# A change to a kernel

A Trainium2 kernel in raw Bass. Each change is traced through the code before it is run; then its result is given, and at the end why.

## The inputs

From the reference program:

~~~python
D_MODEL = 1024
BATCH = 1
SEQ = 1024
DEPTH = 1
DEC_BATCH = 1
DEC_SEQ = 64
PAST_LEN = 512
CHUNK = 64
HEAD_DIM = 64
A_HEADS = 8
A_KV = 2
IDX_HEADS = 4
IDX_DIM = 64
TOPK_MAX = 256
Q_BLOCK = 128
B_HEADS = 8
B_KV = 2
WINDOW = 128
W_CHUNKS = WINDOW // CHUNK
A_WIDTH = A_HEADS * HEAD_DIM
B_WIDTH = B_HEADS * HEAD_DIM
N_BUCKETS = 32
MAX_DISTANCE = 1024
EPS = 1e-6
NEG = -1e30
COL_NAMES = ('a_q', 'a_k', 'a_v', 'a_z', 'i_q', 'i_k', 'i_w', 'b_q', 'b_k', 'b_v', 'b_z', 'g_a', 'g_b')
COL_SIZES = (A_WIDTH, A_KV * HEAD_DIM, A_KV * HEAD_DIM, A_WIDTH, IDX_HEADS * IDX_DIM, IDX_DIM, IDX_HEADS,
             B_WIDTH, B_KV * HEAD_DIM, B_KV * HEAD_DIM, B_WIDTH, D_MODEL, D_MODEL)
IN_WIDTH = sum(COL_SIZES)
kernel_name = 'hybrid_dsa_swa_stream_step'
_drawn_inputs = setup_inputs
def setup_inputs(seed: int = 0) -> dict:
    key = jax.random.key(seed)
    ks = jax.random.split(key, 22)
    f32 = jnp.float32
    def nrm(k, shape, s=1.0):
        return s * jax.random.normal(k, shape, f32)
    wc = min(WINDOW, PAST_LEN)
    return {
        'x_prompt': nrm(ks[0], (BATCH, SEQ, D_MODEL)),
        'x_sample': nrm(ks[1], (DEC_BATCH, DEC_SEQ, D_MODEL)),
        'cache_a_k': nrm(ks[2], (DEPTH, DEC_BATCH, PAST_LEN, A_KV, HEAD_DIM)),
        'cache_a_v': nrm(ks[3], (DEPTH, DEC_BATCH, PAST_LEN, A_KV, HEAD_DIM)),
        'cache_a_ik': nrm(ks[4], (DEPTH, DEC_BATCH, PAST_LEN, IDX_DIM)),
        'cache_b_k': nrm(ks[5], (DEPTH, DEC_BATCH, wc, B_KV, HEAD_DIM)),
        'cache_b_v': nrm(ks[6], (DEPTH, DEC_BATCH, wc, B_KV, HEAD_DIM)),
        'c_prompt': nrm(ks[7], (BATCH, D_MODEL)),
        'c_sample': nrm(ks[8], (DEC_BATCH, D_MODEL)),
        'norm_g': 1.0 + nrm(ks[9], (DEPTH, D_MODEL), 0.05),
        'w_ada': nrm(ks[10], (DEPTH, D_MODEL, 3 * D_MODEL), 0.5 * D_MODEL ** -0.5),
        'b_ada': nrm(ks[11], (DEPTH, 3 * D_MODEL), 0.01),
        'w_in': nrm(ks[12], (DEPTH, D_MODEL, IN_WIDTH), D_MODEL ** -0.5),
        'a_q_norm': 1.0 + nrm(ks[13], (DEPTH, HEAD_DIM), 0.05),
        'a_k_norm': 1.0 + nrm(ks[14], (DEPTH, HEAD_DIM), 0.05),
        'b_q_norm': 1.0 + nrm(ks[15], (DEPTH, HEAD_DIM), 0.05),
        'b_k_norm': 1.0 + nrm(ks[16], (DEPTH, HEAD_DIM), 0.05),
        'b_sinks': nrm(ks[17], (DEPTH, B_HEADS)),
        'rel_bias': nrm(ks[18], (N_BUCKETS, A_HEADS + B_HEADS), 0.5),
        'w_oa': nrm(ks[19], (DEPTH, A_WIDTH, D_MODEL), A_WIDTH ** -0.5),
        'w_ob': nrm(ks[20], (DEPTH, B_WIDTH, D_MODEL), B_WIDTH ** -0.5),
        'w_out': nrm(ks[21], (DEPTH, D_MODEL, D_MODEL), D_MODEL ** -0.5),
    }
def setup_inputs(seed=0):
    import zlib
    import numpy as np
    out = dict(_drawn_inputs(seed))
    spreads = {}
    factors = {'cache_a_k': 5.068,
     'cache_a_v': 3.998,
     'cache_a_ik': 4.492,
     'b_ada': 4.099,
     'a_q_norm': 8.0,
     'b_q_norm': 43.38,
     'b_sinks': 64.0,
     'rel_bias': 6.302}
    for name, (base, spread) in spreads.items():
        noise = np.random.default_rng([zlib.crc32(name.encode()), seed]).standard_normal(out[name].shape)
        drawn = base * np.exp(spread * noise) if base else spread * noise
        out[name] = jnp.asarray(drawn.astype(out[name].dtype))
    for name, factor in factors.items():
        out[name] = (out[name] * factor).astype(out[name].dtype)
    return out
~~~

## The kernel

This version passes the check below. Parts that the changes do not touch are left out, as marked.

~~~python
import concourse.bass as bass
from concourse import mybir
from contextlib import ExitStack
F32 = mybir.dt.float32
F32R = mybir.dt.float32r
BF16 = mybir.dt.bfloat16
I32 = mybir.dt.int32
ALU = mybir.AluOpType
ACT = mybir.ActivationFunctionType
AX = mybir.AxisListType
D = 1024
KD = D // 128
SEQ, DEC, PAST, WIN = 1024, 64, 512, 128
TOK = SEQ + DEC
NT = SEQ // 128 + 1
SAMPLE = NT - 1
HD = 64
CHUNK = 64
IDX_W = 4 * HD + HD + 4
NAT_W = 1536
CW = 512
GROUPS = [(0, 384), (384, 384), (768, 320)]
# ... lines 23 to 28 left out
def rows_of(t):
    return DEC if t == SAMPLE else 128
# ... lines 31 to 34 left out
def build_program(nc, t):
    ctx = ExitStack()
    with ctx:
        def at(name, shape, dt, offset):
            return nc.alloc_sbuf_tensor_at(name, shape, dt, offset=SBUF0 + offset)
        def sem(name):
            return ctx.enter_context(nc.semaphore(name))
        PS = ctx.enter_context(nc.psum_tensor("PS", [128, 8, 512], F32))
        def bank(b):
            return PS[:, b, :]
        HH = at("HH", [128, KD, TOK], F32R, 0)
        HL = at("HL", [128, KD, TOK], F32R, 34816)
        WB = 69632
        WH = [at(f"WH{i}", [128, KD, CW], F32R, WB + 32768 * i) for i in range(2)]
        WL = [at(f"WL{i}", [128, KD, CW], F32R, WB + 32768 * i + 16384) for i in range(2)]
        RAW = at("RAW", [128, 4, CW], F32, WB + 65536)
        XB = WB + 65536 + 8192
        XT = at("XT", [128, KD, TOK], F32, XB)
        IQT = at("IQT", [128, 4, TOK], F32R, XB)
        IKT = at("IKT", [128, 2, SEQ], F32R, XB + 17408)
        IKTS = at("IKTS", [128, 2, PAST + DEC], F32R, XB + 25600)
# ... lines 56 to 62 left out
        MASK = at("MASK", [128, 5184], BF16, XB + 24448)
        SCB = XB + 34816
# ... lines 65 to 87 left out
        IDF = small("IDF", [128, 128])
        IDR = small("IDR", [128, 128], F32R)
        IDB = small("IDB", [128, 128], BF16)
        GAM = small("GAM", [128, 4, HD])
# ... lines 92 to 109 left out
        NM = small("NM", [128, 2, 8])
        DEN = small("DEN", [128, 2, 8])
# ... lines 112 to 121 left out
        RYQ = at("RYQ", [128, NT * 20], F32, XB + 23552)
# ... lines 123 to 150 stand in the diff
        ATX = at("ATX", [128, 4, DEC], F32, SCB + 16384)
        RDX = at("RDX", [128, 4, 128], F32, 67584)
# ... lines 153 to 166 stand in the diff
        GT = at("GT", [128, 3, 2, 384], F32, XB + 16384)
        TM = at("TM", [128, 2, 3, 384], F32, XB + 25600)
# ... lines 169 to 187 left out
        snat = nc.dram_tensor("snat", [TOK, NAT_W], F32).ap()
# ... lines 189 to 191 left out
        btad = nc.dram_tensor("btad", [128, 8, 1024], F32).ap()
        btbd = nc.dram_tensor("btbd", [128, 8, 256], F32).ap()
# ... lines 194 to 231 left out
        lo_done = sem("lo_done")
# ... lines 233 to 250 left out
        kva_in = sem("kva_in")
        kvb_in = sem("kvb_in")
        kvc_in = sem("kvc_in")
        rest_in = sem("rest_in")
# ... lines 255 to 270 stand in the diff
        tr_pe = sem("tr_pe")
        tev_dve = sem("tev_dve")
        tev_act = sem("tev_act")
# ... lines 274 to 305 left out
        for tt in range(2, NT):
            SOFF[tt] = o
            o += keys_of(tt)
        MOFF = {}
        o = 0
        for tt in range(NT):
            MOFF[tt] = o
            o += keys_of(tt)
        PARTS = [(0, 128), (128, 512), (512, TOK)]
        SQ_ACT = (1, 3, 4, 5, 6, 7)
        HORDER = [(f, part) for f in range(2) for part in range(3)]
        W_HI = {4: 8, 5: 12}
        GK = KD + 1
        def tcols(tt):
            return slice(128 * tt, 128 * tt + rows_of(tt))
        CHUNKS = [("idx", 0, IDX_W)]
# ... lines 322 to 324 left out
        NCH = len(CHUNKS)
        PIECES = []
# ... lines 327 to 331 left out
        NP = len(PIECES)
# ... lines 333 to 353 left out
        HEADS = [4 * (i % 2) + i // 2 for i in range(8)]
        SPAIRS = [0, 2, 1, 3]
        UNITS = [(tt, br, h) for tt in range(NT) for br in range(2) for h in (SPAIRS if tt == SAMPLE else HEADS)]
        NU = len(UNITS)
        U8 = 16 * SAMPLE
        GEND = [max(u for u, x in enumerate(UNITS) if x[:2] == (g // 2, g % 2)) + 1 for g in range(2 * NT)]
        AZ = [(0, 0), (0, 1), (1, 0), (1, 1), (2, 0), (2, 1)]
# ... lines 361 to 363 left out
        def unit_keys(u):
            tt, br, _ = UNITS[u]
            return keys_b(tt) if br else keys_of(tt)
        def paired(u):
            return unit_keys(u) <= 256
# ... lines 369 to 374 stand in the diff
            return (max([v for v in range(u) if PSLOT[v] == PSLOT[u] - 3]) // 2 + 1) if PSLOT[u] >= 3 else 0
# ... lines 376 to 379 left out
        TP = {s: [] for s in range(S0, S1)}
        for s in range(S0, S1):
            if 0 <= s - 3 < NU and not paired(s - 3):
                for j in range((unit_keys(s - 3) + 511) // 512):
                    TP[s].append(("P", s - 3, j))
# ... lines 385 to 406 stand in the diff
# ... lines 407 to 410 left out
        def prep(s, after):
# ... lines 412 to 427 stand in the diff
                eng.wait_ge(tev_dve, v)
# ... lines 429 to 435 stand in the diff
            q = TIDX[x]
            eng.wait_ge(tr_pe, q + 1)
            src = bank(4 + q % 3).rearrange("p (b n) -> p b n", b=4)
            if x[0] == "P":
# ... lines 440 to 452 left out
                else:
                    if full:
# ... lines 455 to 467 stand in the diff
                eng.wait_ge(att_done, g + 1)
                dst = ats(g)
                if g // 2 == SAMPLE:
# ... lines 471 to 490 stand in the diff
            link(nc.vector.tensor_scalar(i, v.bitcast(I32), 1, None, ALU.arith_shift_right))
            link(nc.vector.tensor_scalar(i, i, -1.0, float(0x5F3759DF), ALU.mult, ALU.add))
# ... lines 493 to 511 left out
        def _(sp):
# ... lines 513 to 579 left out
            for p, (c, j, w) in enumerate(PIECES):
# ... lines 581 to 606 left out
                if c == NCH - 1 and j == 0:
                    sp.wait_ge(piece_pe, PEND[NCH - 2])
                    for i in range(3):
# ... lines 610 to 632 stand in the diff
            sp.dma_start(VB[:], vp[:, :, 1408:1536]).then_inc(kvb_in, 16)
            sp.dma_start(BTA[:, :, 768:1024], btad[:, :, 768:1024]).then_inc(kvc_in, 16)
# ... lines 635 to 656 left out
            for s in range(S0, S1):
# ... lines 658 to 660 left out
                if s in BT_AT:
                    tt = BT_AT[s]
                    if tt >= 3:
                        sp.wait_ge(min_done, 16 * (tt - 1) + 1)
# ... lines 665 to 677 stand in the diff
                if s in RB_AT:
                    g = RB_AT[s]
                    n = nh(g // 2)
                    wait_evac(sp, TIDX[("R", g, 0)])
                    sp.dma_start(rdd[g, 0:n, :], RDT[0:n, g % 2, :]).then_inc(rdd_out[g % 2], 16)
                if s - 1 in RB_AT:
# ... lines 684 to 688 left out
# ... lines 689 to 705 stand in the diff
                    if g in RGX:
                        wait_evac(sp, TIDX[("R", g, 0)])
# ... lines 708 to 771 left out
        def _(pool):
# ... lines 773 to 835 left out
            def wo_low(j):
                pool.wait_ge(ow_hi, j + 1)
                nc.gpsimd.tensor_tensor(WOL[j % 2][:], ORAW[:, j % 2, :, :], WOH[j % 2][:].bitcast(F32), ALU.subtract).then_inc(ow_lo, 1)
            pool.wait_ge(wgate_pe, GK)
            pool.wait_ge(rms_ready, 1)
            for s in range(S0, S1):
# ... lines 842 to 882 stand in the diff
# ... lines 883 to 885 left out
# ... lines 886 to 898 stand in the diff
                g0, gn = GROUPS[g]
                pool.wait_ge(m_hi, i + 1)
                nc.gpsimd.tensor_tensor(ML[:, MLP[j], g0:g0 + gn], TM[:, i % 2, 2, 0:gn], MH[:, j, g0:g0 + gn].bitcast(F32), ALU.subtract).then_inc(m_lo, 1)
# ... lines 902 to 919 left out
        def _(act):
# ... lines 921 to 984 left out
            def nat_evac(c, j, p):
# ... lines 986 to 993 left out
                else:
                    nc.scalar.activation(dst, bank(pbank(p))[0:r, :], ACT.Copy).then_inc(nat_copied, 1)
                act.wait_ge(nat_copied, p + 1)
# ... lines 997 to 1003 stand in the diff
# ... lines 1004 to 1045 left out
            for p, (c, j, w) in enumerate(PIECES):
# ... lines 1047 to 1054 left out
                else:
# ... lines 1056 to 1058 left out
                    else:
# ... lines 1060 to 1064 left out
                        if z == GK:
                            act.wait_ge(wgate_pe, GK)
                            nc.scalar.activation(GSB[:], bank(6)[:, 0:D // 4], ACT.Copy).then_inc(gate_sb, 1)
                if j < KD:
# ... lines 1069 to 1076 stand in the diff
                act.wait_ge(z_in[g], 16)
# ... lines 1078 to 1082 left out
            def z_load(g):
                for i in range(2):
                    act.wait_ge(att_out[i], 16 * 3 * (g + 1))
                g0, gn = GROUPS[g]
# ... lines 1087 to 1093 stand in the diff
                    for i in range(2):
                        nc.scalar.dma_start(BTAP[DEC * i:DEC * (i + 1), :, :], btad.rearrange("p (a b) j -> p a b j", b=2)[0:DEC, :, i, 384:384 + PAST + DEC]
                                            ).then_inc(btp_in[0], 16)
                if s == U8 - 4:
                    act.wait_ge(pv_pe, (U8 - 8) // 2)
                    for i in range(2):
# ... lines 1100 to 1107 stand in the diff
                    for j in range(2):
                        nc.scalar.dma_start(ORAW[:, j, :, :], t["w_o"].rearrange("(k p) n -> p k n", p=128)[:, :, 128 * j:128 * (j + 1)]).then_inc(oraw_in[j], 16)
# ... lines 1110 to 1122 stand in the diff
                    tt, br, h = UNITS[u]
                    r, nk = 128, unit_keys(u)
                    act.wait_ge(min_done, u + 1)
                    nc.scalar.activation(PB[u % NPB][0:r, 0:nk], PB[u % NPB][0:r, 0:nk], ACT.Exp, scale=-1.0,
                                         bias=NM[0:r, br, h:h + 1], accum_out=DEN[0:r, br, h:h + 1]).then_inc(exp_done, 1)
# ... lines 1128 to 1139 left out
                    nc.scalar.activation(ES[:, 0, :], SD[:], ACT.Exp).then_inc(sink_act, 1)
# ... lines 1141 to 1153 stand in the diff
            nc.scalar.activation(WOH[1][:], ORAW[:, 1, :, :], ACT.Copy).then_inc(ow_hi, 1)
# ... lines 1155 to 1194 left out
        def _(dve):
            V = nc.vector
            steps = [0]
            def link(ins):
                steps[0] += 1
                ins.then_inc(dve_step, 1)
                dve.wait_ge(dve_step, steps[0])
# ... lines 1202 to 1319 left out
            for tt in range(2):
                nk = keys_of(tt)
                link(V.memset(MASK[:, MOFF[tt]:MOFF[tt] + nk], 0.0))
# ... lines 1323 to 1328 stand in the diff
            dve.wait_ge(piece_ev, PEND[3])
            rsqrt_chain(link, RYQ[:], SSQ[:], RVQ[:], RIQ[:], RTQ[:], 1.0 / HD)
            ry = RYQ[:].rearrange("p (t h) -> p t h", h=10)[:, :, 0:8]
            V.tensor_scalar(ry, ry, -HD ** -0.5, None, ALU.mult).then_inc(rms_ready, 1)
            pick_rounds((SAMPLE,), KSEL_S // 8, 3)
            def attention_low(q):
                g, half = AZ[q]
# ... lines 1336 to 1338 left out
                V.tensor_tensor(ZL[:, ks, g0:g0 + gn], ZST[g][:, ks, :], ZH[:, ks, g0:g0 + gn].bitcast(F32), ALU.subtract).then_inc(az_lo, 1)
# ... lines 1340 to 1356 stand in the diff
                    dve.wait_ge(kvc_in, 32)
# ... lines 1358 to 1370 left out
                if 0 <= s < NU:
                    u = s
                    tt, br, h = UNITS[u]
# ... lines 1374 to 1380 stand in the diff
                        bias = BTBP[:, h, :] if tt == SAMPLE else BTB[:, h, j0:j0 + nk]
                        init = (NSINKP if tt == SAMPLE else NSINK)[:, h:h + 1]
# ... lines 1383 to 1389 stand in the diff
                    tt = SINK_AT[s]
                    n = nh(tt)
                    dve.wait_ge(min_done, GEND[2 * tt + 1])
                    if tt >= 1:
# ... lines 1394 to 1400 stand in the diff
                    tt, br = g // 2, g % 2
# ... lines 1402 to 1451 left out
        def _(pe):
# ... lines 1453 to 1605 left out
            def transposes(x):
# ... lines 1607 to 1626 left out
                elif x[0] == "R":
# ... lines 1628 to 1690 stand in the diff
                if 0 <= s - 4 < NU and s % 2 == 1:
                    u = s - 5
                    tt, br, h = UNITS[u]
                    r, nk = 128, unit_keys(u)
# ... lines 1695 to 1794 left out
~~~

## The check

Each version is built for the chip and then run in the instruction-level simulator with its race detector on. The run must end, and the outputs must be finite and agree with the reference within bounds. A version can fail by a data race, a semaphore race, a deadlock, NaN or inf, wrong values, a read of memory that it has not written, or a refusal by the build. The simulator fills memory that was never written with NaN and refuses most reads of bytes that still belong to an earlier tile. The race detector takes semaphore waits and drains, with what follows from them, as order. Queue order serves between TensorE's matmuls and transposes, except in the row-tile case below; on another engine it does not order a compute instruction's write after an earlier compute instruction's read, whatever the distance. It also counts as data races, when nothing orders them, two engines on one PSUM bank and 32-partition quadrant, reads included; two matmuls from different row tiles of one tiling mode into one bank and quadrant; and two Pool instructions in which different Q7 cores both read or both write the same 16 partitions, the cores being counted from each operand's start partition. A wait on an engine's compute instruction covers its earlier compute instructions. Most reads of SBUF or PSUM bytes last written under another tensor's name are refused, padding included.

## Change 1, to the kernel above

~~~diff
--- before.py
+++ after.py
@@ -123,28 +123,24 @@
         assert SBUF0 + off[0] + 9792 + 720 <= 229344, off[0]
         BTA = at("BTA", [128, 8, 1024], F32, 0)
         BTB = at("BTB", [128, 8, 256], F32, 32768)
-        KTA = at("KTA", [128, 2, 2, SEQ], F32R, 40960)
-        KTAS = at("KTAS", [128, 2, 2, PAST + DEC], F32R, 57344)
-        QKV = at("QKV", [128, 2, NAT_W], F32, WB)
-        QS = at("QS", [128, 16, 2, HD], F32R, WB + 12288)
-        KS = at("KS", [128, 4, 4, HD], F32R, WB + 20480)
-        QT = [at("QT0", [128, 16, 128], F32R, WB + 24576), at("QT1", [128, 16, 128], F32R, WB + 65536)]
-        QTP = at("QTP", [128, 16, DEC], F32R, WB + 24576)
+        KTAS = at("KTAS", [128, 2, PAST + DEC], F32R, 57344)
+        QKV = at("QKV", [128, NAT_W], F32, WB)
+        KT = at("KT", [128, 2, 2, SEQ], F32R, WB + 8192)
+        QT = [at("QT0", [128, 2, 8, 128], F32R, WB + 24576), at("QT1", [128, 2, 8, 128], F32R, WB + 65536)]
+        QTP = at("QTP", [128, 2, 8, DEC], F32R, WB + 24576)
         BTAP = at("BTAP", [128, 4, PAST + DEC], F32, 23552)
         BTBP = at("BTBP", [128, 4, WIN + DEC], F32, 121856)
-        IDP = at("IDP", [DEC, 2, DEC], BF16, 66560)
+        IDP = at("IDP", [128, 2, DEC], BF16, 66560)
         SINKP = at("SINKP", [128, 4], F32, 66816)
         NSINKP = at("NSINKP", [128, 4], F32, 66848)
-        BT0 = at("BT0", [128, 8, 128], F32, WB + 65536)
+        BT0 = [at("BT0A", [128, 4, 128], F32, WB + 6144), at("BT0B", [128, 4, 128], F32, SCB + 16384)]
         VA0 = at("VA0", [128, 128], F32, SCB + 18432)
-        KTB = at("KTB", [128, 2, 2, SEQ], F32R, 102400)
-        KTBS = at("KTBS", [128, 2, 2, WIN + DEC], F32R, 118784)
+        KTBS = at("KTBS", [128, 2, WIN + DEC], F32R, 118784)
         VA = at("VA", [128, 8, 128], F32, 121856)
         VAS = at("VAS", [128, 5, 128], F32, 125952)
         VB = at("VB", [128, 8, 128], F32, 128512)
         VBS = at("VBS", [128, 2, 128], F32, 132608)
-        XNB = at("XNB", [128, 20, HD], F32, XB + 8192)
-        XG = at("XG", [128, 20, HD], F32, XB + 13312)
+        XX = [at("XX0", [128, 20, HD], F32, XB + 8192), at("XX1", [128, 20, HD], F32, XB + 13312)]
         PB = [at(f"PB{i}", [128, 1024], F32, o) for i, o in enumerate((XB, XB + 4096, SCB, SCB + 4096, off[0] + 4096))]
         NPB = len(PB)
         RB = at("RB", [128, 4, 128], F32, 67584)
@@ -153,14 +149,13 @@
         RDT = at("RDT", [8, 2, 128], F32, 133632)
         PT = [at("PT0", [128, 1024], F32, SCB + 8192), at("PT1", [128, 1024], F32, SCB + 12288),
               at("PT2", [128, 1024], F32, XB + 18432)]
-        KSC = at("KSC", [128, 2, 4, HD], F32R, SCB + 16384)
         ATS = at("ATS", [128, 2, 4, 128], F32, off[0])
         CK = at("CK", [128, 5, 128], F32, off[0] + 8192)
         ZH = at("ZH", [128, KD, TOK], F32R, 0)
         ZL = at("ZL", [128, KD, TOK], F32R, 34816)
         MH = at("MH", [128, KD, TOK], F32R, 69632)
         ML = at("ML", [128, KD, TOK], F32R, 104448)
-        ZST = [at(f"ZST{g}", [128, KD, GROUPS[g][1]], F32, (WB, WB + 12288, 98304)[g]) for g in range(3)]
+        ZST = [at(f"ZST{g}", [128, KD, GROUPS[g][1]], F32, (102400, WB, WB + 12288)[g]) for g in range(3)]
         WOH = [at("WOH0", [128, KD, 128], F32R, 135168), at("WOH1", [128, KD, 128], F32R, XB)]
         WOL = [at("WOL0", [128, KD, 128], F32R, 139264), at("WOL1", [128, KD, 128], F32R, XB + 4096)]
         ORAW = at("ORAW", [128, 2, KD, 128], F32, XB + 8192)
@@ -255,16 +250,13 @@
         bta_in = sem("bta_in")
         btp_in = [sem(f"btp_in{i}") for i in range(2)]
         zt_in = [sem(f"zt_in{i}") for i in range(2)]
-        qkv_in = [sem(f"qkv_in{i}") for i in range(2)]
+        qkv_in = sem("qkv_in")
         rms_ready = sem("rms_ready")
         xg_ready = sem("xg_ready")
         xn4_ready = sem("xn4_ready")
-        qs_hi = sem("qs_hi")
-        qs_lo = sem("qs_lo")
+        split_hi = sem("split_hi")
         k_out = sem("k_out")
         copy_out = sem("copy_out")
-        cache_hi = sem("cache_hi")
-        cache_lo = sem("cache_lo")
         qk_pe = sem("qk_pe")
         min_done = sem("min_done")
         exp_done = sem("exp_done")
@@ -369,6 +361,13 @@
         PSLOT = []
         for u in range(NU):
             PSLOT.append(PSLOT[-1] if paired(u) and u % 2 else len(set(PSLOT)))
+        def scores_of(u):
+            b = 2 * (u % 2)
+            if unit_keys(u) > 512:
+                return PS[:, b:b + 2, :].rearrange("p b n -> p (b n)")
+            return bank(b + u // 2 % 2)
+        def scores_free(u):
+            return u if max(unit_keys(u), unit_keys(u - 2) if u >= 2 else 0) > 512 else u - 2
         def p_col(u, b):
             return 128 * (b + (u % 2) * ((unit_keys(u) + 127) // 128) * paired(u))
         def slot_free(u):
@@ -385,22 +384,19 @@
             if 0 <= s - 4 < NU and paired(s - 4) and s % 2 == 0:
                 TP[s].append(("P", s - 4, 0))
         for tt in range(NT):
-            base = 16 * (tt - 1)
-            for j in range(4):
-                TP[base + 9 + j].append(("Q", tt, j))
-            for j in range(2):
-                TP[base + 13 + j].append(("K", tt, j))
+            for n, x in enumerate((("K", tt, 0), ("Q", tt, 0), ("Q", tt, 1))):
+                TP[16 * (tt - 1) + 9 + 2 * n if tt >= 2 else 3 * tt + n - 14].append(x)
         for i in range(5):
             TP[16 * (2 + i) + 6].append(("C", i, 0))
         for g in range(2 * NT):
             TP[GEND[g] + (4 if g in RGX else 3)].append(("R", g, 0))
         TQ = [(s, x) for s in range(S0, S1) for x in TP[s]]
         TIDX = {x: q for q, (_, x) in enumerate(TQ)}
-        EARLY_T = 4
-        assert all(TQ[n][1] == ("Q", 0, n) for n in range(EARLY_T))
+        EARLY_T = 6
+        EARLY_AT = {NP - 6: (0, 1), NP - 5: (2,), NP - 2: (3, 4), NP - 1: (5,)}
+        assert all(TQ[n][1][0] in "KQ" and TQ[n][1][1] == n // 3 for n in range(EARLY_T))
         PREP0 = {16 * (tt - 1): tt for tt in range(NT)}
-        CACHE_STEP = {16 * (2 + i): i for i in range(5)}
-        LOAD_AT, NORM_AT, SPLIT_AT = -7, -5, 2
+        LOAD_AT, NORM_AT, STORE_AT = -7, -5, 2
         RD_AT, FIN_AT = ({GEND[g] + d: g for g in range(2 * NT)} for d in (1, 4))
         RB_AT = {GEND[g] + 4: g for g in range(2 * NT) if g not in RGX}
         ZR_AT = {GEND[g] + 8: g for g in range(2 * NT) if g not in RGX}
@@ -412,16 +408,20 @@
             return PREP0.get(s - after)
         def k_stores(tt):
             return tt + 1 + (tt >= SAMPLE - 1) + (tt >= SAMPLE)
+        def split(x):
+            return x[0] in "QKC"
         EV = []
         for q, (_, x) in enumerate(TQ):
-            if x[0] == "P" and unit_keys(x[1]) > 512:
+            if split(x):
+                EV.append("L")
+            elif x[0] == "P" and unit_keys(x[1]) > 512:
                 EV.append("SV"[x[2]])
             elif x[0] == "R" and x[1] in RGX:
                 EV.append("V")
             else:
                 EV.append("V" if EV.count("V") <= EV.count("S") else "S")
         def evacs(q):
-            return EV[:q + 1].count("V"), EV[:q + 1].count("S")
+            return EV[:q + 1].count("V") + EV[:q + 1].count("L"), EV[:q + 1].count("S")
         def wait_evacs(eng, q):
             v, a = evacs(q)
             if v:
@@ -429,7 +429,35 @@
             if a:
                 eng.wait_ge(tev_act, a)
         def wait_evac(eng, q):
-            eng.wait_ge(tev_dve if EV[q] == "V" else tev_act, evacs(q)[EV[q] == "S"])
+            eng.wait_ge(tev_act if EV[q] == "S" else tev_dve, evacs(q)[EV[q] == "S"])
+        def split_parts(x):
+            q = TIDX[x]
+            src = bank(4 + q % 3).rearrange("p (b n) -> p b n", b=4)
+            if x[0] == "C":
+                dst = KTAS[:, :, 128 * x[1]:128 * (x[1] + 1)] if x[1] < 4 else KTBS[:, :, 0:WIN]
+                return [(dst[:, 0, :], dst[:, 1, :], src[:, 0, :])]
+            tt, r = x[1], rows_of(x[1])
+            if x[0] == "Q":
+                dst = (QTP if tt == SAMPLE else QT[tt % 2])[:, :, 4 * x[2]:4 * x[2] + 4, :]
+                return [(dst[:, 0, :, :], dst[:, 1, :, :], src[:, :, 0:r])]
+            if tt == SAMPLE:
+                return [(dst[:, 0, c:c + r], dst[:, 1, c:c + r], src[:, br, 0:r])
+                        for br, (dst, c) in enumerate(((KTAS, PAST), (KTBS, WIN)))]
+            return [(KT[:, :, 0, tcols(tt)], KT[:, :, 1, tcols(tt)], src[:, 0:2, :])]
+        def split_high(act, x):
+            act.wait_ge(tr_pe, TIDX[x] + 1)
+            if x == ("Q", 1, 0):
+                act.wait_ge(lo_done, KD * NCH)
+            if x[0] == "Q" and x[1] >= 2:
+                act.wait_ge(qk_pe, 16 * (x[1] - 1))
+            for high, _, src in split_parts(x):
+                last = nc.scalar.copy(high, src)
+            last.then_inc(split_hi, 1)
+        def split_low(dve, x):
+            dve.wait_ge(split_hi, EV[:TIDX[x] + 1].count("L"))
+            for high, low, src in split_parts(x):
+                last = nc.vector.tensor_tensor(low, src, high.bitcast(F32), ALU.subtract)
+            last.then_inc(tev_dve, 1)
         def last_t(u):
             return TIDX[("P", u - u % 2 * paired(u), (unit_keys(u) + 511) // 512 - 1)]
         def t_evac(eng, copy, x, done):
@@ -455,13 +483,6 @@
                         last = copy(dst[:, 0:full, 0:r], src[:, 0:full, 0:r])
                     if part:
                         last = copy(dst[0:part, full, 0:r], src[0:part, full, 0:r])
-            elif x[0] == "Q":
-                if x[1] == 1:
-                    eng.wait_ge(min_done, 8)
-                if x[1] >= 2:
-                    eng.wait_ge(qk_pe, 16 * (x[1] - 1))
-                r = rows_of(x[1])
-                last = copy(QTP[:, 4 * x[2]:4 * x[2] + 4, :] if x[1] == SAMPLE else QT[x[1] % 2][:, 4 * x[2]:4 * x[2] + 4, :], src[:, :, 0:r])
             elif x[0] == "R" and x[1] in RGX:
                 g = x[1]
                 r = rows_of(g // 2)
@@ -471,20 +492,11 @@
                     eng.wait_ge(qk_pe, U8)
                     dst = ZST[2][:, 4 * (g % 2):4 * (g % 2) + 4, SEQ - GROUPS[2][0]:]
                 last = nc.vector.tensor_tensor(dst, bank(4 + q % 3)[:, 0:4 * r].rearrange("p (b n) -> p b n", b=4), ats(g), ALU.mult)
-            elif x[0] == "R":
+            else:
                 g, n = x[1], nh(x[1] // 2)
                 if g >= 2:
                     eng.wait_ge(rdd_out[g % 2], 16 * (g // 2))
                 last = copy(RDT[0:n, g % 2, :], src[0:n, 0, :])
-            else:
-                if x[0] == "C":
-                    dst = KTAS[:, :, :, 128 * x[1]:128 * (x[1] + 1)] if x[1] < 4 else KTBS[:, :, :, 0:WIN]
-                elif x[1] == SAMPLE:
-                    dst = KTBS[:, :, :, WIN:WIN + DEC] if x[2] else KTAS[:, :, :, PAST:PAST + DEC]
-                else:
-                    dst = (KTB if x[2] else KTA)[:, :, :, tcols(x[1])]
-                r = rows_of(x[1]) if x[0] == "K" else 128
-                last = copy(dst, bank(4 + q % 3).rearrange("p (a b n) -> p a b n", a=2, b=2)[:, :, :, 0:r])
             last.then_inc(done, 1)
         def rsqrt_chain(link, out, ss, v, i, tmp, scale):
             link(nc.vector.tensor_scalar(v, ss, scale, EPS, ALU.mult, ALU.add))
@@ -610,23 +622,25 @@
                         sp.wait_ge(stg_out[i], 16 * ((PEND[3] - NT) // 3))
                     for i in range(2):
                         sp.wait_ge(stg2_out[i], 16 * ((NT + 1 - i) // 2))
-                    for tt in range(2):
-                        sp.dma_start(QKV[:, tt, :], snat[tcols(tt), :]).then_inc(qkv_in[tt], 16)
+                    sp.dma_start(QKV[:], snat[tcols(0), :]).then_inc(qkv_in, 16)
                     for dst, src in ((t["pa_v"], snat[0:SEQ, 640:768]), (t["sa_v"], snat[SEQ:TOK, 640:768]),
                                      (t["pb_v"], snat[SEQ - WIN:SEQ, 1408:1536]),
                                      (t["sb_v"][0:WIN - DEC, :], t["cache_bv"][DEC:WIN, :]),
                                      (t["sb_v"][WIN - DEC:WIN, :], snat[SEQ:TOK, 1408:1536]),
                                      (t["sb_k"][0:WIN - DEC, :], t["cache_bk"][DEC:WIN, :])):
                         sp.dma_start(dst, src).then_inc(copy_out, 16)
+                if c == NCH - 1 and j == 3:
+                    sp.wait_ge(xg_ready, 1)
+                    sp.dma_start(QKV[:], snat[tcols(1), :]).then_inc(qkv_in, 16)
                 if c == NCH - 1 and j == 9:
                     sp.wait_ge(bias_out, 16 * 5)
-                    sp.wait_ge(lo_done, KD * NCH)
-                    sp.dma_start(BT0[:], btad[:, :, 896:1024]).then_inc(kva_in, 16)
+                    sp.dma_start(BT0[0][:], btad[:, 0:4, 896:1024]).then_inc(kva_in, 16)
                     sp.wait_ge(mask_done, NT)
+                    sp.dma_start(BT0[1][:], btad[:, 4:8, 896:1024]).then_inc(kva_in, 16)
                     sp.dma_start(VA0[:], snat[0:128, 640:768]).then_inc(kva_in, 16)
                 if c == NCH - 1 and j == 8:
                     sp.wait_ge(xn4_ready, 1)
-                    sp.dma_start(t["pa_k"][tcols(0), :], XNB[:, 8:10, :]).then_inc(k_out, 16)
+                    sp.dma_start(t["pa_k"][tcols(0), :], XX[0][:, 8:10, :]).then_inc(k_out, 16)
             sp.wait_ge(piece_pe, NP)
             vp = snat[0:SEQ, :].rearrange("(n p) c -> p n c", p=128)
             sp.dma_start(BTB[:], btbd).then_inc(kvb_in, 16)
@@ -665,13 +679,13 @@
                     sp.dma_start(BTA[:, :, 896 - 128 * tt:1024 - 128 * tt], btad[:, :, 896 - 128 * tt:1024 - 128 * tt]).then_inc(bta_in, 16)
                 tt = prep(s, LOAD_AT)
                 if tt is not None and tt >= 2:
-                    sp.wait_ge(xg_ready, tt - 1)
-                    sp.dma_start(QKV[0:rows_of(tt), tt % 2, :], snat[tcols(tt), :]).then_inc(qkv_in[tt % 2], 16)
+                    sp.wait_ge(xg_ready, tt)
+                    sp.dma_start(QKV[0:rows_of(tt), :], snat[tcols(tt), :]).then_inc(qkv_in, 16)
                 if s in ZT_AT:
                     g = ZT_AT[s]
                     r = rows_of(g // 2)
                     if g == 2 * SAMPLE + 1:
-                        sp.wait_ge(tr_pe, TIDX[("C", 4, 0)] + 1)
+                        sp.wait_ge(min_done, 8)
                     elif g >= 2:
                         sp.wait_ge(att_out[g % 2], 16 * (g // 2))
                     sp.dma_start(ats(g), gz[512 * (g % 2):512 * (g % 2) + 512, tcols(g // 2)].rearrange("(b p) n -> p b n", p=128)).then_inc(zt_in[g % 2], 16)
@@ -689,17 +703,17 @@
                     for kv in range(2):
                         sp.dma_start(RB[HD * kv:HD * (kv + 1), :, 0:r],
                                      bass.AP(rdd.tensor, 1024 * g + 4 * r * kv, [[0, HD], [r, 4], [1, r]])).then_inc(rb_in, 16)
-                tt = prep(s, SPLIT_AT)
+                tt = prep(s, STORE_AT)
                 if tt is not None:
                     r = rows_of(tt)
                     if tt >= 1:
                         sp.wait_ge(xn4_ready, tt + 1)
                         dst = t["sa_k"] if tt == SAMPLE else t["pa_k"][tcols(tt), :]
-                        sp.dma_start(dst, XNB[0:r, 8:10, :]).then_inc(k_out, 16)
+                        sp.dma_start(dst, XX[tt % 2][0:r, 8:10, :]).then_inc(k_out, 16)
                     if tt == SAMPLE:
-                        sp.dma_start(t["sb_k"][WIN - DEC:WIN, :], XNB[0:r, 18:20, :]).then_inc(k_out, 16)
+                        sp.dma_start(t["sb_k"][WIN - DEC:WIN, :], XX[tt % 2][0:r, 18:20, :]).then_inc(k_out, 16)
                     if tt == SAMPLE - 1:
-                        sp.dma_start(t["pb_k"], XNB[0:r, 18:20, :]).then_inc(k_out, 16)
+                        sp.dma_start(t["pb_k"], XX[tt % 2][0:r, 18:20, :]).then_inc(k_out, 16)
                 if s in OUT_AT:
                     g = OUT_AT[s]
                     tt, br = g // 2, g % 2
@@ -842,41 +856,22 @@
                 tt = prep(s, NORM_AT)
                 if tt is not None:
                     r = rows_of(tt)
-                    q = QKV[0:r, tt % 2, :]
-                    pool.wait_ge(qkv_in[tt % 2], 16 * (tt // 2 + 1))
-                    for g, (c0, h0, n) in enumerate(((0, 0, 8), (512, 8, 2), (768, 10, 8), (1280, 18, 2))):
-                        last = nc.gpsimd.tensor_tensor(
-                            XG[0:r, h0:h0 + n, :], q[:, c0:c0 + 64 * n].rearrange("p (h d) -> p h d", h=n),
-                            GAM[0:r, g:g + 1, :].broadcast_to([r, n, HD]), ALU.mult)
+                    x = XX[tt % 2][0:r, :, :]
+                    pool.wait_ge(qkv_in, 16 * (tt + 1))
+                    if tt >= 2:
+                        pool.wait_ge(k_out, 16 * k_stores(tt - 2))
+                        pool.wait_ge(tr_pe, TIDX[("Q", tt - 2, 1)] + 1)
+                    for g, (c0, h0) in enumerate(((0, 0), (512, 8), (768, 10), (1280, 18))):
+                        if g % 2:
+                            last = nc.gpsimd.tensor_tensor(x[:, h0:h0 + 2, :], QKV[0:r, c0:c0 + 128].rearrange("p (h d) -> p h d", h=2),
+                                                           GAM[0:r, g:g + 1, :].broadcast_to([r, 2, HD]), ALU.mult)
+                        else:
+                            nc.gpsimd.tensor_tensor(x[:, h0:h0 + 8, :].rearrange("p (j k) d -> p k j d", k=2),
+                                                    QKV[0:r, c0:c0 + 512].rearrange("p (k j d) -> p k j d", k=2, j=4),
+                                                    GAM[0:r, g:g + 1, :].unsqueeze(1).broadcast_to([r, 2, 4, HD]), ALU.mult)
                     last.then_inc(xg_ready, 1)
                     pool.wait_ge(xg_ready, tt + 1)
-                    if tt >= 1:
-                        pool.wait_ge(k_out, 16 * k_stores(tt - 1))
-                        pool.wait_ge(qs_lo, tt)
-                    nc.gpsimd.tensor_tensor(XNB[0:r, :, :], XG[0:r, :, :],
-                                            RYQ[0:r, 20 * tt:20 * tt + 20].unsqueeze(2).broadcast_to([r, 20, HD]), ALU.mult).then_inc(xn4_ready, 1)
-                tt = prep(s, SPLIT_AT)
-                if tt is not None:
-                    r = rows_of(tt)
-                    if tt >= 1:
-                        pool.wait_ge(tr_pe, TIDX[("K", tt - 1, 1)] + 1)
-                    for br in range(2):
-                        ry = RYQ[0:r, 20 * tt + 10 * br:20 * tt + 10 * br + 10]
-                        nc.gpsimd.tensor_tensor(QS[0:r, 8 * br:8 * br + 8, 0, :], XG[0:r, 10 * br:10 * br + 8, :],
-                                                ry[:, 0:8].unsqueeze(2).broadcast_to([r, 8, HD]), ALU.mult)
-                        for d in range(2):
-                            last = nc.gpsimd.tensor_tensor(KS[0:r, 2 * br:2 * br + 2, d, :], XG[0:r, 10 * br + 8:10 * br + 10, :],
-                                                           ry[:, 8:10].unsqueeze(2).broadcast_to([r, 2, HD]), ALU.mult)
-                    last.then_inc(qs_hi, 1)
-                    pool.wait_ge(qs_hi, tt + 1)
-                    for br in range(2):
-                        nc.gpsimd.tensor_tensor(QS[0:r, 8 * br:8 * br + 8, 1, :], XNB[0:r, 10 * br:10 * br + 8, :],
-                                                QS[0:r, 8 * br:8 * br + 8, 0, :].bitcast(F32), ALU.subtract)
-                    for b in range(2):
-                        for br in range(2):
-                            last = nc.gpsimd.tensor_tensor(KS[0:r, 2 * br:2 * br + 2, 2 + b, :], XNB[0:r, 10 * br + 8:10 * br + 10, :],
-                                                           KS[0:r, 2 * br:2 * br + 2, 0, :].bitcast(F32), ALU.subtract)
-                    last.then_inc(qs_lo, 1)
+                    nc.gpsimd.tensor_tensor(x, x, RYQ[0:r, 20 * tt:20 * tt + 20].unsqueeze(2).broadcast_to([r, 20, HD]), ALU.mult).then_inc(xn4_ready, 1)
                 if s == NU - 1:
                     wo_low(0)
                 if s in ZR_AT:
@@ -886,13 +881,6 @@
                     pool.wait_ge(rb_in, 32 * (g + 1))
                     z = ATS[:, g % 2, :, 0:r]
                     nc.gpsimd.tensor_tensor(z, z, RB[:, :, 0:r], ALU.mult).then_inc(zr_done, 1)
-                if s in CACHE_STEP:
-                    i = CACHE_STEP[s]
-                    pool.wait_ge(cache_hi, i + 1)
-                    for b in range(2):
-                        last = nc.gpsimd.tensor_tensor(KSC[:, :, 2 + b, :], CK[:, i, :].rearrange("p (h d) -> p h d", h=2),
-                                                       KSC[:, :, 0, :].bitcast(F32), ALU.subtract)
-                    last.then_inc(cache_lo, 1)
             wo_low(1)
             for i in range(3 * KD):
                 j, g = OPROJ[i]
@@ -997,7 +985,7 @@
                 blocks = [b for b in range(8) if (8 * (c - 1) + b) % 12 < 10]
                 for b in blocks:
                     f = 8 * (c - 1) + b
-                    head = 10 * (f // 12) + f % 12
+                    head = 10 * (f // 12) + (2 * (f % 12 % 4) + f % 12 // 4 if f % 12 < 8 else f % 12)
                     v = bank(pbank(p))[0:r, HD * b:HD * (b + 1)]
                     src, out = (dst[:, HD * b:HD * (b + 1)], half_sum(c, 0)[:, b // 2, HD * (b % 2):HD * (b % 2 + 1)]) if packed(p) else (v, v)
                     last = nc.scalar.activation(out, src, ACT.Square, accum_out=SSQ[0:r, 20 * j + head:20 * j + head + 1])
@@ -1069,8 +1057,8 @@
                     w_hi(KD * (c + 1) + j)
                 if c == 2 and j < 5:
                     bias_table(j)
-                if c == NCH - 1 and j == 9:
-                    t_evac(act, nc.scalar.copy, TQ[1][1], tev_act)
+                for n in EARLY_AT.get(p, ()):
+                    split_high(act, TQ[n][1])
             def attention_high(q):
                 g, half = AZ[q]
                 g0, gn = GROUPS[g]
@@ -1087,7 +1075,6 @@
                 nc.scalar.dma_start(ZST[g][:], attd.rearrange("(k p) n -> p k n", p=128)[:, :, g0:g0 + gn]).then_inc(z_in[g], 16)
             for s in range(S0, S1):
                 if s == U8 - 12:
-                    act.wait_ge(xg_ready, NT)
                     z_load(0)
                 if s == U8 - 7:
                     act.wait_ge(min_done, U8 - 8)
@@ -1100,8 +1087,8 @@
                         nc.scalar.dma_start(BTBP[DEC * i:DEC * (i + 1), :, :], btbd.rearrange("p (a b) j -> p a b j", b=2)[0:DEC, :, i, 0:WIN + DEC]
                                             ).then_inc(btp_in[1], 16)
                 if s == U8 + 2:
-                    act.wait_ge(qs_lo, NT)
-                    act.wait_ge(tr_pe, TIDX[("K", SAMPLE, 1)] + 1)
+                    act.wait_ge(qk_pe, U8)
+                    act.wait_ge(tr_pe, TIDX[("Q", SAMPLE, 1)] + 1)
                     act.wait_ge(xn4_ready, NT)
                     act.wait_ge(k_out, 16 * k_stores(SAMPLE))
                     z_load(1)
@@ -1110,13 +1097,13 @@
                 if s == 0:
                     nc.scalar.activation(ES[:, 1, :], IDF[:, 0:8], ACT.Exp)
                     act.wait_ge(mask_done, NT)
-                if s == 32:
-                    act.wait_ge(rest_in, 96)
                 if s == NU:
                     act.wait_ge(sink_sum, NT)
                     nc.scalar.activation(ES[:, 0, 0:4], SD[:, 0:4], ACT.Exp).then_inc(sink_act, 1)
                 for x in TP[s]:
-                    if EV[TIDX[x]] == "S" and TIDX[x] != 1:
+                    if split(x) and TIDX[x] >= EARLY_T:
+                        split_high(act, x)
+                    elif EV[TIDX[x]] == "S":
                         t_evac(act, nc.scalar.copy, x, tev_act)
                 if 0 <= s < NU:
                     u = s
@@ -1141,13 +1128,6 @@
                 if s == NU + 3:
                     act.wait_ge(min_done, NU)
                     attention_high(2)
-                if s in CACHE_STEP:
-                    i = CACHE_STEP[s]
-                    if i >= 1:
-                        act.wait_ge(tr_pe, TIDX[("C", i - 1, 0)] + 1)
-                    for d in range(2):
-                        last = nc.scalar.activation(KSC[:, :, d, :], CK[:, i, :].rearrange("p (h d) -> p h d", h=2), ACT.Copy)
-                    last.then_inc(cache_hi, 1)
             act.wait_ge(pv_pe, NU // 2)
             attention_high(3)
             act.wait_ge(oraw_in[1], 16)
@@ -1323,6 +1303,7 @@
                 V.memset(MASK[0:CHUNK, MOFF[tt] + nk - CHUNK:MOFF[tt] + nk], NEG_BIG).then_inc(mask_done, 1)
             for i in range(2):
                 dve.wait_ge(stg2_out[i], 16 * ((NT + 1 - i) // 2))
+            link(V.memset(MASK[DEC:128, MOFF[SAMPLE]:MOFF[SAMPLE] + PAST + DEC], 0.0))
             pick_rounds((2, 3), KSEL // 8 - EARLY_ROUNDS, 4)
             for pair in ((4, 5), (6, 7)):
                 pick_rounds(pair, KSEL // 8, 4)
@@ -1340,17 +1321,18 @@
             for s in range(S0, S1):
                 if s == 0:
                     dve.wait_ge(gated_out, 64)
-                    dve.wait_ge(kva_in, 32)
+                    dve.wait_ge(kva_in, 48)
                     for i in range(3):
                         dve.wait_ge(stg_out[i], 16 * NST[i])
                     dve.wait_ge(mask_done, NT)
                 if s == 6:
                     dve.wait_ge(kvb_in, 32)
                     for i in range(2):
-                        V.tensor_copy(IDP[:, i, :], IDF[0:DEC, 0:DEC])
+                        V.tensor_copy(IDP[0:DEC, i, :], IDF[0:DEC, 0:DEC])
                         half = slice(DEC * i, DEC * (i + 1))
                         V.tensor_copy(SINKP[half, :], SINK[half, :].rearrange("p (a b) -> p a b", b=2)[:, :, i])
                         V.tensor_scalar(NSINKP[half, :], SINK[half, :].rearrange("p (a b) -> p a b", b=2)[:, :, i], -1.0, None, ALU.mult)
+                    V.memset(IDP[DEC:128, :, :], 0.0)
                     V.memset(BTB[0:CHUNK, :, 192:256], NEG_BIG)
                     link(V.memset(BTB[CHUNK:128, :, 0:64], NEG_BIG))
                 if s == 16:
@@ -1374,7 +1356,7 @@
                     r, nk = 128, unit_keys(u)
                     if br == 0:
                         j0 = 896 - 128 * tt
-                        bias = BTAP[:, h, :] if tt == SAMPLE else BTA[:, h, j0:j0 + nk] if tt else BT0[:, h, :]
+                        bias = BTAP[:, h, :] if tt == SAMPLE else BTA[:, h, j0:j0 + nk] if tt else BT0[h // 4][:, h % 4, :]
                         init = 3.0e38
                     else:
                         j0 = 128 if tt == 0 else 0
@@ -1383,7 +1365,7 @@
                     dve.wait_ge(qk_pe, u + 1)
                     if u >= NPB:
                         dve.wait_ge(tr_pe, last_t(u - NPB) + 1)
-                    v = PS[0:r, 2 * (u % 2):2 * (u % 2) + 2, :].rearrange("p b n -> p (b n)")[:, 0:nk]
+                    v = scores_of(u)[:, 0:nk]
                     V.tensor_tensor_reduce(out=PB[u % NPB][0:r, 0:nk], in0=v, in1=bias, scale=1.0, scalar=init,
                                            op0=ALU.add, op1=ALU.min, accum_out=NM[0:r, br, h:h + 1]).then_inc(min_done, 1)
                 if s in SINK_AT:
@@ -1394,7 +1376,9 @@
                         dve.wait_ge(sink_act, tt)
                     V.tensor_tensor(SD[:, 0:n], NM[:, 1, 0:n], (SINKP if tt == SAMPLE else SINK)[:], ALU.add).then_inc(sink_sum, 1)
                 for x in TP[s]:
-                    if EV[TIDX[x]] == "V":
+                    if split(x):
+                        split_low(dve, x)
+                    elif EV[TIDX[x]] == "V":
                         t_evac(dve, V.tensor_copy, x, tev_dve)
                 if s in RD_AT:
                     g = RD_AT[s]
@@ -1628,63 +1612,63 @@
                     g, n = x[1], nh(x[1] // 2)
                     pe.wait_ge(rden_done, g + 1)
                     last = T.transpose(out[0:n, 0:128], RDEN[:, g % 2, 0:n], IDF[:])
+                elif x[0] == "C":
+                    last = T.transpose(out[:, 0:128], CK[:, x[1], :], IDF[:])
                 else:
-                    if x[0] == "C":
-                        r = 128
-                        pe.wait_ge(cache_lo, x[1] + 1)
-                        src = [KSC[:, kv, 2 * p:2 * p + 2, :] for kv in range(2) for p in range(2)]
-                    else:
-                        r = rows_of(x[1])
-                        pe.wait_ge(qs_lo, x[1] + 1)
-                        if x[0] == "Q":
-                            src = [QS[0:r, 4 * x[2] + b, :, :] for b in range(4)]
-                        else:
-                            src = [KS[0:r, 2 * x[2] + kv, 2 * p:2 * p + 2, :] for kv in range(2) for p in range(2)]
-                    for b in range(4):
-                        last = T.transpose(out[:, 128 * b:128 * b + r].bitcast(F32R), src[b].rearrange("p a d -> p (a d)"), IDR[0:r, 0:r])
+                    r = rows_of(x[1])
+                    pe.wait_ge(xn4_ready, x[1] + 1)
+                    first = [10 * x[2] + 2 * b for b in range(4)] if x[0] == "Q" else [8, 18]
+                    for b, h0 in enumerate(first):
+                        last = T.transpose(out[:, 128 * b:128 * b + r],
+                                           XX[x[1] % 2][0:r, h0:h0 + 2, :].rearrange("p a d -> p (a d)"), IDF[0:r, 0:r])
                 last.then_inc(tr_pe, 1)
             for p in range(NT + 1, NP):
                 piece(p)
                 if p in GATE_AT:
                     ada_gate(GATE_AT[p])
-                for n in {NP - 4: (0, 1), NP - 2: (2, 3)}.get(p, ()):
+                for n in EARLY_AT.get(p, ()):
                     transposes(TQ[n][1])
             pe.wait_ge(piece_ev, NP)
             pe.wait_ge(mask_done, NT)
             for s in range(S0, S1):
                 if s == 0:
-                    pe.wait_ge(kva_in, 32)
+                    pe.wait_ge(kva_in, 48)
                 if s == 8:
                     pe.wait_ge(kvb_in, 32)
                 if s == 16:
                     pe.wait_ge(kvc_in, 32)
                 if s == 32:
                     pe.wait_ge(rest_in, 96)
-                if 0 <= s < NU:
-                    u = s
-                    tt, br, h = UNITS[u]
-                    nk = unit_keys(u)
+                if 0 <= s < NU and s % 2 == 0:
+                    tt, br, h = UNITS[s]
+                    nk = unit_keys(s)
                     if h == 0:
-                        wait_evacs(pe, TIDX[("K", tt, 1)])
-                    if u >= 2:
-                        pe.wait_ge(min_done, u - 1)
+                        wait_evacs(pe, TIDX[("Q", tt, br)])
+                    if scores_free(s) > 0:
+                        pe.wait_ge(min_done, scores_free(s))
                     if br == 0:
-                        keys, k0 = (KTAS if tt == SAMPLE else KTA), 0
+                        keys, k0 = (KTAS if tt == SAMPLE else KT[:, 0]), 0
                     else:
-                        keys, k0 = (KTBS, 0) if tt == SAMPLE else (KTB, 128 * max(tt - 1, 0))
-                    q = QTP[:, 8 * br + 2 * h:8 * br + 2 * h + 2, :].rearrange("p a n -> p (a n)") if tt == SAMPLE else QT[tt % 2][:, 8 * br + h, :]
-                    ident = IDP[:].rearrange("p a n -> p (a n)") if tt == SAMPLE else IDB[:]
-                    kv = h // 2 if tt == SAMPLE else h // 4
+                        keys, k0 = (KTBS, 0) if tt == SAMPLE else (KT[:, 1], 128 * max(tt - 1, 0))
+                    last = {}
                     for b in range(0, nk, 512):
                         m = min(512, nk - b)
-                        out = PS[:, 2 * (u % 2) + b // 512, 0:m]
-                        for part in range(2):
-                            last = T.matmul(out, q, keys[:, kv, part, k0 + b:k0 + b + m],
-                                            start=(part == 0), stop=(part == 1 and br == 1))
+                        for n, (pq, pk) in enumerate(((0, 0), (1, 0), (0, 1))):
+                            for u in (s, s + 1):
+                                half = slice(HD * (u % 2), HD * (u % 2) + HD)
+                                if tt == SAMPLE:
+                                    q = QTP[half, pq, 4 * br + 2 * h:4 * br + 2 * h + 2, :].rearrange("p a n -> p (a n)")
+                                else:
+                                    q = QT[tt % 2][half, pq, 4 * br + h, :]
+                                last[u] = T.matmul(scores_of(u)[:, b:b + m], q, keys[half, pk, k0 + b:k0 + b + m],
+                                                   start=(n == 0), stop=(n == 2 and br == 1))
+                    for u in (s, s + 1):
                         if br == 0:
-                            r = rows_of(tt)
-                            last = T.matmul(out, ident, MASK[0:r, MOFF[tt] + b:MOFF[tt] + b + m], start=False, stop=True)
-                    last.then_inc(qk_pe, 1)
+                            ident = IDP[:].rearrange("p a n -> p (a n)") if tt == SAMPLE else IDB[:]
+                            for b in range(0, nk, 512):
+                                m = min(512, nk - b)
+                                last[u] = T.matmul(scores_of(u)[:, b:b + m], ident, MASK[:, MOFF[tt] + b:MOFF[tt] + b + m], start=False, stop=True)
+                        last[u].then_inc(qk_pe, 1)
                 for x in TP[s]:
                     if TIDX[x] >= EARLY_T:
                         transposes(x)
~~~

### Trace

1. Hunks in order.
- Buffers: KTA, KTB, QS, KS, KSC, XNB and XG go. KT lands at WB+8192, QKV becomes one slot, and QT gains a high/low dim. IDP grows to 128 rows, BT0 splits in two, XX0/XX1 take XB+8192 and XB+13312, and the ZST slots rotate.
- Semaphores: `qkv_in` becomes one semaphore. `qs_*` and `cache_*` go and `split_hi` arrives.
- Helpers `scores_of` and `scores_free`; new TP steps and EARLY_AT; EV kind "L"; `split_high` on ACT and `split_low` on DVE.
- SP: QKV loads, BT0 loads, ZT wait, K stores from XX.
- Pool: norm directly into XX[tt % 2], with new `k_out` and `tr_pe` waits.
- ACT: head order of the squares, early splits, z_load waits.
- DVE: zero rows in MASK and IDP, and the score views. PE: transposes from XX/CK, and QK in row-tile pairs.

2. Space in the WB area. QKV is 1536·4 = 6144 bytes, ending at WB+6144. BT0A takes 2048 to WB+8192, KT takes 16384 to WB+24576, and QT0 takes 8192 to WB+32768. QT1 takes WB+65536..+73728, which is XB. These are disjoint. BT0B fills SCB+16384..+18432, just below VA0. IDP is 256 bytes from 66560 and ends where SINKP begins.

3. Are the heads matched? Pool writes `"p (j k) d -> p k j d"`, so position 2j+k holds head 4k+j. A transpose of positions 2b, 2b+1 puts head b on partitions 0-63 and head 4+b on 64-127. HEADS runs 0, 4, 1, 5, so unit s uses h and s+1 uses h+4. The matmul's `half` and `4 * br + h` agree. For SAMPLE, h=0 pairs with 2, columns 0:2, heads 0,1 and 4,5; h=1 pairs with 3. RYQ is stored at `2 * (f % 12 % 4) + f % 12 // 4`: head 4 goes to position 1, as required.

4. Do two row tiles meet in one bank? Even units use bank 0 or 1 and odd units 2 or 3, so the 64-row matmuls of s and s+1 never share a bank. The mask matmul runs over all 128 rows, which is why IDP and MASK get zeros in rows 64-127. MOFF[8] = 4608 and the memset covers 4608..5184, the end of MASK. The memset precedes SAMPLE's picking on DVE. Both operands are written before PE reads them.

5. Is a score bank reused early? A small s waits `min_done` ≥ s-2, so units up to s-3 are done; the previous users of the two banks are s-4 and s-3. A unit above 512 keys, or one following such a pair, waits for s. For s=32 (tt=2, 384 keys, s-2 small) the wait is 30, covering units 0..29, while banks 0 and 2 were last held by 28 and 29. Closed.

6. Split path. ACT writes high after `tr_pe`. DVE waits `split_hi` at the count of L entries, reads the same bank, then raises `tev_dve`, counted as V plus L. ACT and DVE are thus ordered on the bank. QT1 lies on RAW; `lo_done` guards its first write. QT0/QT1 reuse waits `qk_pe` 16·(tt-1), enough for tt-2. The bank allocation of the late pieces is left out.

7. KT is indexed [br, part], since `split_parts` writes `KT[:, :, 0, …]` as high from blocks 0:2. `KT[:, 0]` therefore gives branch a with parts next. CK is read directly by PE after its `rest_in` 96 wait at s=32; the first C is at 38.

8. QKV on one semaphore: load tt is issued after `xg_ready` ≥ tt, and that increment follows Pool's wait `qkv_in` ≥ 16·tt. Only one load is in flight, so the shared semaphore is unambiguous.

9. K stores get the same question, since XX is now double-buffered. Before, Pool waited `k_out` at `16 * k_stores(tt - 1)` ahead of writing XNB; store tt could not yet exist, so the count was the total issued. Now it reads `if tt >= 2: pool.wait_ge(k_out, 16 * k_stores(tt - 2))`. For tt=2 this is 16·1 = 16, meant for store 0 from XX0.

10. Which stores can be outstanding at that point? Store 0 is issued at j==8 after `xn4_ready` 1. Pool's tt=1 pass has no `k_out` wait; it writes XX1 and raises `xn4_ready` to 2. SP at s=2 waits `xn4_ready` 2 and issues store 1, also `.then_inc(k_out, 16)`. Nothing printed on SP waits for store 0 between. So, by the `k_out` waits alone, when Pool at s=11 waits for 16, stores 0 and 1 may both be in flight on one semaphore.

11. Does the SP queue order them? The Trainium skill's DMA page says completion is not FIFO per issuing engine, and that a wait on a semaphore shared by two in-flight DMAs can be met by the later one's increments. Hence, unless some other wait shows store 0 done, the 16 can come from store 1, with store 0 still reading XX0 while Pool overwrites it. `tr_pe` on Q(0,1) covers only PE's reads. The later waits repeat this pattern: by the `k_out` waits alone, tt=3 waits 32 while store 2 may be out. Other overlapping streams in this kernel carry one semaphore per slot (`att_out`, `rdd_out`, `zt_in`); `k_out` does not.

12. ZST0 now sits at 102400 and ZST1 at WB, both under MH/ML. The waits of those writers are left out, so nothing is settled there. z_load(1) waits `qk_pe` U8, `xn4_ready` NT and all `k_out`, which clears QKV and KT.

13. Weighing: arithmetic, layout and banks hold on the printed lines. The suspected `k_out` wait is met at Pool's tt=2 pass and depends on no left-out arithmetic. It should be reported as a semaphore race, with a data race on XX0 as its consequence, unless an unseen line orders the two stores.

Verdict before the run: it fails with a semaphore race (chance of passing: 12 in 100).

### Result

The version passed the check. It also gave the right result on a Trainium2 chip.

## Why change 1 passed

A near version failed with a data race:

~~~text
PsumBankConflict: PSUM bank conflict (core 0): PE WRITE(PS) and the earlier PE WRITE(PS) both use PSUM bank 2, partitions 0-31, and nothing orders them: the earlier instruction is PE instruction #4397 and engine PE is only synchronized with PE instructions through #4387. PSUM collision: two Tensor Engine matmuls from different row tiles (stationary operands at SBUF partitions 64 and 0, tiling mode 64x128) write the same PSUM bank quadrant (partitions 0-127 and 0-127) without ordering. The PE array runs different row tiles of one tiling mode concurrently; on trn2 this is NRT error 1004 (PSUM_COLLISION) at 4 or more fp32 columns per matmul and silently wrong sums at 1-2 columns.
[cut]
~~~

From that version to this one:

~~~diff
--- before.py
+++ after.py
@@ -131,5 +131,5 @@
         BTAP = at("BTAP", [128, 4, PAST + DEC], F32, 23552)
         BTBP = at("BTBP", [128, 4, WIN + DEC], F32, 121856)
-        IDP = at("IDP", [DEC, 2, DEC], BF16, 66560)
+        IDP = at("IDP", [128, 2, DEC], BF16, 66560)
         SINKP = at("SINKP", [128, 4], F32, 66816)
         NSINKP = at("NSINKP", [128, 4], F32, 66848)
@@ -1304,4 +1304,5 @@
             for i in range(2):
                 dve.wait_ge(stg2_out[i], 16 * ((NT + 1 - i) // 2))
+            link(V.memset(MASK[DEC:128, MOFF[SAMPLE]:MOFF[SAMPLE] + PAST + DEC], 0.0))
             pick_rounds((2, 3), KSEL // 8 - EARLY_ROUNDS, 4)
             for pair in ((4, 5), (6, 7)):
@@ -1328,8 +1329,9 @@
                     dve.wait_ge(kvb_in, 32)
                     for i in range(2):
-                        V.tensor_copy(IDP[:, i, :], IDF[0:DEC, 0:DEC])
+                        V.tensor_copy(IDP[0:DEC, i, :], IDF[0:DEC, 0:DEC])
                         half = slice(DEC * i, DEC * (i + 1))
                         V.tensor_copy(SINKP[half, :], SINK[half, :].rearrange("p (a b) -> p a b", b=2)[:, :, i])
                         V.tensor_scalar(NSINKP[half, :], SINK[half, :].rearrange("p (a b) -> p a b", b=2)[:, :, i], -1.0, None, ALU.mult)
+                    V.memset(IDP[DEC:128, :, :], 0.0)
                     V.memset(BTB[0:CHUNK, :, 192:256], NEG_BIG)
                     link(V.memset(BTB[CHUNK:128, :, 0:64], NEG_BIG))
@@ -1663,9 +1665,8 @@
                     for u in (s, s + 1):
                         if br == 0:
-                            r = rows_of(tt)
                             ident = IDP[:].rearrange("p a n -> p (a n)") if tt == SAMPLE else IDB[:]
                             for b in range(0, nk, 512):
                                 m = min(512, nk - b)
-                                last[u] = T.matmul(scores_of(u)[:, b:b + m], ident, MASK[0:r, MOFF[tt] + b:MOFF[tt] + b + m], start=False, stop=True)
+                                last[u] = T.matmul(scores_of(u)[:, b:b + m], ident, MASK[:, MOFF[tt] + b:MOFF[tt] + b + m], start=False, stop=True)
                         last[u].then_inc(qk_pe, 1)
                 for x in TP[s]:
~~~

The riskiest place is the mask product that closes each branch-a score. The change splits QK into 64-row matmuls: odd units read `half` at partition 64 and write banks from `2 * (u % 2)`, so bank 2 or 3. Even units use partition 0 and banks 0 or 1, so the pair itself never shares a bank.

The near version kept `MASK[0:r, ...]` with `r = rows_of(tt)`, 64 for SAMPLE. Its mask matmul then sat in row tile 0, after an odd unit's matmuls from row tile 64 in the same bank, with no wait between them. The message names that: stationary operands at 64 and 0, mode 64x128, bank 2. It does not name the lines, but in the printed code only the SAMPLE mask product of an odd unit puts a 64-row matmul from partition 0 into a bank that a partition-64 matmul writes, and the repair changes no matmul but the SAMPLE mask products. The deciding rule, from the check and the message and agreeing with the PSUM page of the Trainium skill, is that queue order does not serve between two matmuls from different row tiles of one tiling mode into one bank and quadrant.

Here `MASK[:, ...]` and a 128-row `IDP` make it a full-height matmul, which is not a row tile of the 64-row mode. `V.memset(IDP[DEC:128, :, :], 0.0)` and the memset of MASK from 4608 to 5184 make the extra rows add exact zero. Both run on DVE, and PE's `min_done` waits before the SAMPLE units come later than either.

The trace in hindsight. Steps 9 to 11 decided the forecast. They took `pool.wait_ge(k_out, 16 * k_stores(tt - 2))` as a near-certain semaphore race. The value is right: 16 at tt=2, with store 0 from XX0 and store 1 from XX1 both counting on `k_out`. What was assumed is that no wait separates them; step 10 itself spoke only of printed lines and step 13 allowed for an unseen one, yet the verdict put the chance of passing at 12 in 100.

The check reported no race there and the chip result was right. What orders the stores is in the printed lines: just before this wait Pool waits `qkv_in` for load tt, which SP issued on the same queue, over the same DMA engines, after stores tt-2 and tt-1. The skill's DMA warning about a shared semaphore stands, and one good chip run does not refute it.

Step 11's comparison with the per-slot semaphores proves no race by itself: the new `qkv_in` is a single semaphore too, and is safe because, as step 8 found, only one load is in flight. The passing version keeps the suspected `k_out` wait.

Step 4 was sound, and named the real risk: the extra zero rows exist so that the mask product spans all 128 rows. It should have weighed more.

To carry over. When a contraction is split into 64-row tiles, check every other matmul accumulating into the same bank, above all a short-row one such as a 64-row mask product, for a different row tile. A shared-semaphore suspicion that rests on partly printed queues should be forecast as possible, not certain.
